# A change to a kernel

A Trainium2 kernel in raw Bass. Each change is traced through the code before it is run; then its result is given, and at the end why.

## The inputs

From the reference program:

~~~python
D_MODEL = 1024
BATCH = 1
SEQ = 1024
DEPTH = 4
DEC_BATCH = 8
DEC_SEQ = 1
PAST_LEN = 1024
PAGE_SIZE = 128
N_MIXERS = 3
N_LAYERS_A = (DEPTH + 2) // 3
N_LAYERS_B = (DEPTH + 1) // 3
N_LAYERS_C = DEPTH // 3
NORM_EPS = 1e-6
LN_EPS = 1e-5
A_EXPAND = 2
D_A = A_EXPAND * D_MODEL
CHUNK = 128
A_GROUPS = 4
HEAD_DIM = 64
N_HEADS = D_MODEL // HEAD_DIM
N_KV_HEADS = N_HEADS // 8
Q_PER_KV = N_HEADS // N_KV_HEADS
WINDOW = 128
ROPE_THETA = 10000.0
D_RNN = D_MODEL
C_BLOCKS = 4
C_BLOCK_W = D_RNN // C_BLOCKS
CONV_W = 4
LRU_C = 8.0
kernel_name = 'hybrid_gmlp_swa_rglru_decode_step'
~~~

The reference program's inputs, by name, type and shape:

~~~text
x_prompt: float32 [1, 1024, 1024]
x_sample: float32 [8, 1, 1024]
cache_b_k: float32 [1, 8, 128, 2, 64]
cache_b_v: float32 [1, 8, 128, 2, 64]
state_c_conv: float32 [1, 8, 3, 1024]
state_c_h: float32 [1, 8, 1024]
norm_pre: float32 [4, 1024]
norm_post: float32 [4, 1024]
a_w_in: float32 [2, 1024, 6144]
a_ln_g: float32 [2, 2048]
a_ln_b: float32 [2, 2048]
a_w_s: float32 [2, 4, 128, 128]
a_b_s: float32 [2, 4, 128]
a_w_out: float32 [2, 2048, 1024]
b_w_in: float32 [1, 1024, 2304]
b_sinks: float32 [1, 16]
b_w_out: float32 [1, 1024, 1024]
c_w_in: float32 [1, 1024, 2048]
c_conv_w: float32 [1, 4, 1024]
c_conv_b: float32 [1, 1024]
c_w_a: float32 [1, 4, 256, 256]
c_b_a: float32 [1, 1024]
c_w_x: float32 [1, 4, 256, 256]
c_b_x: float32 [1, 1024]
c_lam: float32 [1, 1024]
c_w_out: float32 [1, 1024, 1024]
~~~

## The kernel

This version passes the check below. Parts that the changes do not touch are left out, as marked.

~~~python
from contextlib import ExitStack
import numpy as np
import concourse.bass as bass
from concourse import mybir
F32 = mybir.dt.float32
F32R = mybir.dt.float32r
ALU = mybir.AluOpType
ACT = mybir.ActivationFunctionType
AX = mybir.AxisListType
P = 128
D = 1024
KT = D // P
# ... lines 13 to 15 left out
CH = 3
CW = NT // CH
# ... lines 18 to 21 left out
WIN = 128
# ... lines 23 to 25 left out
W_RING = 3
SCALE = HD ** -0.5
A_EARLY = 3
LAST = KT - 3
TRIPLE = ((0, 0), (1, 0), (2, 0), (0, 1), (0, 2), (1, 1), (2, 1), (1, 2), (2, 2))
SQ_RING = 15
X_PARTS = (4, 2, 2)
A_PLAIN = 6
A_PAIRS = (3 * MA - A_PLAIN) // 2
# ... lines 35 to 38 left out
N_OPS = 7
# ... lines 40 to 43 left out
        self.result = 0
        self.plain = 0
    def take(self, units, results, plain):
        at = self.unit, self.result, self.plain
# ... lines 48 to 53 left out
        self.sem, self.base = sem, base
    def at(self, n):
        return self.sem, n + self.base
# ... lines 57 to 75 left out
def build(nc, io):
    with ExitStack() as ctx:
# ... lines 78 to 80 left out
        W_AT = base
# ... lines 82 to 85 left out
        def at(name, offset, shape, dtype=F32):
            size = 4
            for n in shape[1:]:
                size *= n
            assert offset + size <= END, (name, offset + size - END)
            return nc.alloc_sbuf_tensor_at(name, shape, dtype, offset=offset)
# ... lines 92 to 99 left out
        w_hi = at("w_hi", W_AT, [P, W_RING, 8, P], F32R)
        w_raw = at("w_raw", W_AT + W_RING * 4096, [P, W_RING, 8, P])
        w_lo = at("w_lo", W_AT + W_RING * 4096, [P, W_RING, 8, P], F32R)
        x = at("x", X_AT, [P, KT, NT])
        rx = keep("rx", [P, NT])
        sq_at = small[0]
        sqt = keep("sqt", [P, NT])
        ssq = keep("ssq", [P, NT])
        vt = at("vt", sq_at, [P, NBLK, P])
        ident = keep("ident", [P, P])
        ones = keep("ones", [P, P])
        decay_t = keep("decay_t", [P, 6, KT])
        g_pre = keep("g_pre", [P, 4, KT])
        g_post = keep("g_post", [P, 4, KT])
# ... lines 114 to 116 left out
        eps = keep("eps", [P, 8])
# ... lines 118 to 122 left out
        sq_own = at("sq_own", a_at + 2592, [P, CW])
        ps = ctx.enter_context(nc.psum_tensor("ps", [P, 8, 512], F32))
        w_loaded = [sem(f"w_loaded{j}") for j in range(W_RING)]
        w_hi_done, w_lo_done = sem("w_hi_done"), sem("w_lo_done")
        w_first, w_first_high, w_first_low = sem("w_first"), sem("w_first_high"), sem("w_first_low")
        result = sem("result")
        evac = [sem("evac0"), sem("evac1")]
# ... lines 130 to 133 left out
        x_own = [sem(f"x_own{c}") for c in range(CH)]
# ... lines 135 to 139 left out
        layers = []
# ... lines 141 to 307 left out
        final = sem("final")
# ... lines 309 to 316 left out
        def part(c):
            return slice(c * CW, (c + 1) * CW)
# ... lines 319 to 325 left out
        for L in layers:
# ... lines 327 to 334 left out
        def ring(u):
            return ordinal[u] % W_RING
        def weighed(u):
            return ordinal[u] + 1
# ... lines 339 to 346 left out
        T_PLACE = {"t1": (0, FIRST), "t3": (0, SECOND), "t2": (HT, SECOND), "t4": (HT, FIRST)}
        def t_raw(name, j):
            k0, cols = T_PLACE[name]
# ... lines 350 to 381 left out
        def triple_done(L, j, c):
            return 3 * (L.r1 - 3) + TRIPLE.index((j, c)) + 1
        def triple_slot(j):
            return (j + 1) % 2
        def squared(L, j, c):
            return L.ysq_done.at(LAST + TRIPLE.index((j, c)) + 1)
        def summed(L, j, c):
# ... lines 389 to 394 stand in the diff
        STEP_PIECES = {0: ((2, 0, KT),), 1: ((3, 0, HALF),), 2: ((3, HALF, KT), (4, 0, KT)),
                       18: ((28, 0, HALF),), 19: ((28, HALF, KT), (29, 0, KT)), 20: ((30, 0, HALF),), 21: ((30, HALF, KT), (31, 0, KT)),
                       22: ((32, 0, HALF),), 23: ((32, HALF, KT),), 24: ((33, 0, KT), (34, 0, HALF)), 25: ((34, HALF, KT),), 26: ((35, 0, KT),)}
        def step_pieces(i):
            if i in STEP_PIECES or i > 18:
                return STEP_PIECES.get(i, ())
            return tuple((p, 0, KT) for p in range(1 + 3 * i // 2, 1 + 3 * (i + 1) // 2))
        def pieces_ended(entries):
            return [p for p, _, end in entries if end == KT]
# ... lines 404 to 416 left out
        def _(sp):
            def weights(u):
                if ordinal[u] >= W_RING:
                    sp.wait_ge(result, results_at_end[ordinal[u] - W_RING])
                sp.dma_start(w_raw[:, ring(u)], io["wu"][u].rearrange("p (k m) -> p k m", m=P)
                             ).then_inc(w_loaded[ring(u)], 16)
            def x_load(c, g):
                ks = slice(g * KT // X_PARTS[c], (g + 1) * KT // X_PARTS[c])
                sp.dma_start(x[:, ks, part(c)], io["xt"].rearrange("k p n -> p k n")[:, ks, part(c)]).then_inc(x_in[c][g], 16)
            for half in range(2):
                ks = slice(4 * half, 4 * half + 4)
# ... lines 428 to 439 left out
            sp.dma_start(g_post[:], io["g_post"]).then_inc(consts, 16)
# ... lines 441 to 462 left out
            def x_back(L, tiles=range(KT)):
# ... lines 464 to 471 left out
            def pairs(L):
# ... lines 473 to 531 left out
                last = N_OPS * (A_PAIRS - 1)
                for first, done in ((0, 3), (4, 3), (8, 5)):
                    sp.wait_ge(*L.prod.at(last + done))
                    for m in range(first, first + 4):
                        y_load(m)
                sp.wait_ge(*L.prod.at(last + 7))
# ... lines 538 to 543 left out
            for L, prev in zip(layers, [None] + layers):
                while u < L.u1:
# ... lines 546 to 554 left out
                    if u == L.u0 + 2 and prev is not None:
                        for c in range(CH):
                            sp.wait_ge(*prev.x_new.at(KT * c + KT))
                            sp.dma_start(io["x_save"].rearrange("k p n -> p k n")[:, :, part(c)], x[:, :, part(c)]
                                         ).then_inc(x_saved, 16)
                    if u == L.u0 + 3 and L.kind != "a":
                        if prev is not None:
                            sp.wait_ge(*L.x_saved.at(16 * CH))
                        sp.wait_ge(*L.h_done.at(CH * KT))
                        sp.wait_ge(*L.sq_done.at(CH * KT))
# ... lines 565 to 576 left out
                    if L.kind == "b" and u == L.u0 + 5:
                        sp.wait_ge(*L.k_rot.at(1))
                        sp.dma_start(io["kp"], L.kf[:, T - WIN:T]).then_inc(L.kout.sem, 16)
                        sp.dma_start(io["ks"][:, WIN - 1, :], L.kf[:, T:NT]).then_inc(L.kout.sem, 16)
                        sp.dma_start(io["ks"][:, 0:WIN - 1, :], io["kct"][:, 1:WIN, :]).then_inc(L.kout.sem, 16)
# ... lines 582 to 586 left out
                    if L.kind == "b" and u == L.u1 - KT + 2:
                        sp.wait_ge(*L.Hh.at(STEPS))
                        sp.wait_ge(*L.y_lo_done.at(1))
                        sp.wait_ge(*L.kout.at(16 * 6))
                        x_back(L)
                    if L.kind == "b" and u == L.u0 + 8:
                        sp.wait_ge(*L.vtok_done.at(2))
# ... lines 594 to 605 stand in the diff
                for i in range(STEPS):
                    p = i % 2
                    pool.wait_ge(*L.X.at(i + 1))
                    if i == 0:
                        nc.gpsimd.memset(L.minus[:], -1.0)
                        nc.gpsimd.drain()
                    nc.gpsimd.tensor_tensor(L.rq[:, p], L.mx[:, p, 2, :], L.mx[:, p, 3, :], ALU.add)
# ... lines 613 to 621 left out
        def _(pe):
# ... lines 623 to 636 left out
            def unit(w, slot, u, r, hi, lo, ready=None, free=None, between=None):
                pe.wait_ge(w_lo_done, weighed(u))
                if r >= 2:
                    pe.wait_ge(evac[slot], 3 * (r // 2))
                mm = product(slot, w, hi, lo, ready, free, between)
                if free is not None:
                    nc.tensor.drain().then_inc(result, 3)
                else:
                    mm.then_inc(result, 3)
            def piece_of(slot, u, ch, hi, lo, halfway=None):
                for k in range(KT):
                    if halfway is not None and k == KT // 2:
                        halfway()
                    for t, (wt, mv) in enumerate(((w_hi, hi), (w_hi, lo), (w_lo, hi))):
                        mm = nc.tensor.matmul(ps[:, 3 * slot + ch, 0:CW], wt[:, ring(u), k, :], mv[:, k, part(ch)],
                                              start=(k == 0 and t == 0), stop=(k == KT - 1 and t == 2))
                return mm
            def unit_by_parts(u, r, hi, lo, spread=None):
                pe.wait_ge(w_lo_done, weighed(u))
                for ch in range(CH):
                    if spread is not None and ch == 1:
                        spread(2)
                    pe.wait_ge(evac[r % 2], 3 * (r // 2) - 2 + ch)
                    piece_of(r % 2, u, ch, hi, lo).then_inc(result, 1)
# ... lines 661 to 666 left out
            def post(L, c):
                if c:
                    pe.wait_ge(*L.yroot.at(c))
                pe.wait_ge(*summed(L, 1, c))
                pe.wait_ge(*squared(L, 2, c))
                nc.tensor.matmul(ps[:, 6, 0:CW], ones[:, :], ssq[:, part(c)], start=True, stop=False)
                nc.tensor.matmul(ps[:, 6, 0:CW], ones[:, :], rx[:, part(c)], start=False, stop=True).then_inc(L.yssq_mm.sem, 1)
            def last_triple(L, hi, lo):
                u, r = L.u1 - 3, L.r1 - 3
                def piece(j, c):
                    slot = triple_slot(j)
# ... lines 678 to 692 stand in the diff
                    for t, (wt, mv) in enumerate(((w_hi, L.h_hi), (w_lo, L.h_hi), (w_hi, L.h_lo))):
                        if t == 2:
                            pe.wait_ge(*L.h_done.at(KT * c + k + 1))
                        mm = nc.tensor.matmul(ps[:, 3 * j + c, 0:CW], wt[:, ring(u + j), k, :], mv[:, k, part(c)],
                                              start=(k == 0 and t == 0), stop=(k == KT - 1 and t == 2))
                    return mm
                def square_sum(k, c):
# ... lines 700 to 702 left out
                    if k == 3:
                        if c == 1 and prev is not None:
                            pe.wait_ge(*prev.yroot.at(CH))
                        if c == 2:
                            pe.wait_ge(*L.root.at(1))
# ... lines 708 to 711 left out
                def spread_sum(c):
                    pe.wait_ge(*L.sq_copy.at(c + 1))
                    nc.tensor.matmul(ps[:, 7 - c % 2, 0:CW], ones[:, :], rx[:, part(c)], start=True, stop=True).then_inc(L.ssq_mm.sem, 1)
                if prev is None:
                    pe.wait_ge(w_first_low, 1)
                else:
                    pe.wait_ge(w_lo_done, weighed(u))
                for c in range(CH):
                    for j in range(2):
                        if r:
                            pe.wait_ge(evac[j], 3 * (r // 2) + (emptied(2, c) - 6 if j == triple_slot(2) else c - 2))
                    if c == 0:
                        for k in range(KT):
                            pe.wait_ge(*L.hi_done.at(k + 1))
                            if prev is None and k == 4:
                                pe.wait_ge(w_lo_done, 1)
                            mm = products(0, k, 0)
                            if k == KT - 1:
                                mm.then_inc(result, 1)
                            square_sum(k, 0)
                        pe.wait_ge(w_lo_done, weighed(u + 1))
                        for k in range(KT):
                            mm = products(1, k, 0)
                        mm.then_inc(result, 1)
# ... lines 736 to 738 left out
                    else:
                        for k in range(KT):
                            pe.wait_ge(*L.hi_done.at(KT * c + k + 1))
                            for j in range(2):
                                mm = products(j, k, c)
                                if k == KT - 1:
                                    mm.then_inc(result, 1)
# ... lines 746 to 750 left out
            def layer_a(L):
# ... lines 752 to 755 left out
                pe.wait_ge(*L.root.at(CH))
# ... lines 757 to 773 left out
                def layer_sums(c):
# ... lines 775 to 779 left out
                    nc.tensor.matmul(ps[:, 7, 0:CW], ones[:, :], ssq[:, part(c)], start=True, stop=True).then_inc(L.stat_mm.sem, 1)
                def tokens(i, ch):
# ... lines 782 to 787 left out
                    ks, cols = {0: (low_k, half), 3: (high_k, half), 5: (low_k, other), 6: (high_k, other)}[i]
                    return L.h_hi[:, ks, cols], L.h_lo[:, ks, cols]
                def bank_free(p, i):
                    turned = p == A_PAIRS - 1
                    if i == 0:
                        pe.wait_ge(*L.comb.at(4 * p - (1 if turned else 3))) if p else pe.wait_ge(evac[0], 3 * ((r + A_PLAIN) // 2))
                    elif i == 1:
                        pe.wait_ge(*L.comb.at(4 * p - (3 if turned else 1))) if p else pe.wait_ge(evac[1], 3 * ((r + A_PLAIN) // 2))
# ... lines 796 to 805 left out
                def pair_product(p, i):
# ... lines 807 to 813 left out
                    for k in range(HT):
                        for ch in range(2):
                            for t in range(3):
                                hi, lo = tokens(i, ch)
# ... lines 818 to 833 left out
                first = L.y_hi, Tiles([(L.y_lo, k) for k in range(KT)])
                pe.wait_ge(*L.comb.at(4 * A_PAIRS - 1))
                unit(ring(u), 0, u, r, *first, lambda k: L.y_low.at(k + 1))
                pe.wait_ge(*L.comb.at(4 * A_PAIRS))
                unit(ring(u + 1), 1, u + 1, r + 1, *first)
                turn(MA - 1)
                unit(ring(u + 2), 0, u + 2, r + 2, *first)
                mixing(MA - 1)
                unit(ring(u + 3), 1, u + 3, r + 3, *first)
                later_units(2, KT, u, r, *first)
                u, r = u + KT, r + KT
# ... lines 845 to 851 stand in the diff
                def __getitem__(self, key):
                    a, k, c_ = key
                    t, m = self.places[k]
                    return t[a, m, c_]
            def layer_b(L):
                u, r = L.u0, L.r0
                pe.wait_ge(*L.vf_done.at(1))
                pe.wait_ge(*L.root.at(CH))
# ... lines 860 to 867 left out
                def piece(p, first=0, end=KT):
                    w, ch = u + piece_unit(p), piece_part(p)
                    if ch == 0 and first == 0:
                        pe.wait_ge(w_lo_done, weighed(w))
                    if first == 0:
                        if p >= 2:
                            pe.wait_ge(*L.piece_read.at(p - 1))
                        else:
                            pe.wait_ge(evac[0], 3 * ((r + 6) // 2))
# ... lines 877 to 880 left out
                    if end == KT:
                        mm.then_inc(result, 1)
                def scores(i):
# ... lines 884 to 886 left out
                    if i == 0:
                        pe.wait_ge(*L.kset.at(1))
                        pe.wait_ge(evac[0], 3 * ((r + 6) // 2))
                        pe.wait_ge(evac[1], 3 * ((r + 6) // 2))
# ... lines 891 to 926 left out
                def out_part(j, ch, ks):
                    w, slot = u + 18 + j, j % 2
# ... lines 929 to 959 left out
                for i in range(STEPS):
# ... lines 961 to 975 left out
                    if i == STEPS - 1:
                        pe.wait_ge(w_lo_done, weighed(u + 19))
# ... lines 978 to 1002 left out
                for j in range(2):
                    out_part(j, 2, range(KT)).then_inc(result, 3)
                later_units(1, LAST, u + 18, r + 18, L.y_hi, L.y_lo)
                last_triple(L, L.y_hi, L.y_lo)
            def layer_c(L):
# ... lines 1008 to 1013 left out
                def gate_unit(n):
                    u_ = u + KT + 3 * n
                    first = L.gate_result(2 * n, 0)
                    pe.wait_ge(w_lo_done, weighed(u_))
                    pe.wait_ge(*L.xsplit.at(2 * n + 2))
                    for q in range(4):
                        slot = (first + q) % 2
                        pe.wait_ge(evac[slot], 3 * ((first + q) // 2))
# ... lines 1022 to 1027 left out
                        mm.then_inc(result, 3)
# ... lines 1029 to 1032 left out
                units(LAST, u + KT + 12, r + KT + 24, L.y_hi, L.y_lo, lambda k: L.y_lo_done.at(k + 1))
                last_triple(L, L.y_hi, L.y_lo)
            pe.wait_ge(setup, 1)
            for L, prev in zip(layers, [None] + layers):
                first_pair(L, prev)
                if L.kind == "a":
                    layer_a(L)
                elif L.kind == "b":
# ... lines 1041 to 1047 stand in the diff
            nc.scalar.preload_act_table_set("natural_log_exp_and_others")
            def w_high(u):
                if u < N_UNITS:
                    act.wait_ge(w_loaded[ring(u)], 16 * (ordinal[u] // W_RING + 1))
                    nc.scalar.activation(w_hi[:, ring(u)], w_raw[:, ring(u)], ACT.Copy).then_inc(w_hi_done, 1)
            def cross(prev, L):
                def out_squares(j, c):
                    slot = triple_slot(j)
                    if prev.kind == "a":
                        if j == 2:
                            act.wait_ge(result, triple_done(prev, j, c))
                            act.dma_start(x[:, 2:2 + A_EARLY, part(c)], prev.saved.rearrange("k p n -> p k n")[:, 2:2 + A_EARLY, part(c)]
                                          ).then_inc(x_own[c], 16)
                        act.wait_ge(*prev.acc_done.at(LAST + TRIPLE.index((j, c)) + 1))
                        src = prev.acc[:, LAST + j, part(c)]
                    else:
                        act.wait_ge(result, triple_done(prev, j, c))
                        src = ps[:, 3 * slot + c, 0:CW]
                    if j < 2 and (j, c) != (0, 0):
                        squares = [t for t in TRIPLE if t[0] < 2]
                        act.wait_ge(*summed(prev, *squares[squares.index((j, c)) - 1]))
                    nc.scalar.activation(rx[:, part(c)] if j == 2 else sq_own[:, :], src, ACT.Square).then_inc(prev.ysq_done.sem, 1)
                    gain = g_post[:, prev.i, LAST + j:LAST + j + 1]
                    if prev.kind == "a":
                        nc.scalar.activation(src, src, ACT.Copy, scale=gain)
                    else:
                        nc.scalar.activation(prev.acc[:, LAST + j, part(c)], src, ACT.Copy, scale=gain).then_inc(evac[slot], 1)
                def inverse_root(c, sums, signal, copies=1):
                    nc.scalar.activation(rx[:, part(c)], sums, ACT.Ln, scale=1.0 / (copies * D), bias=eps[:, 0:1])
                    nc.scalar.drain()
                    nc.scalar.activation(rx[:, part(c)], rx[:, part(c)], ACT.Exp, scale=-0.5).then_inc(signal.sem, 1)
                def root_post(c):
                    act.wait_ge(*prev.yssq_mm.at(c + 1))
                    inverse_root(c, ps[:, 6, 0:CW], prev.yroot)
                def copy_sums(c):
                    act.wait_ge(*L.sq_sum.at(c + 1))
                    nc.scalar.activation(rx[:, part(c)], ps[:, 7 - c % 2, 0:CW], ACT.Copy).then_inc(L.sq_copy.sem, 1)
# ... lines 1085 to 1087 left out
                def tiles(c, ks):
                    for k in ks:
                        if prev is None:
                            act.wait_ge(x_in[c][k * X_PARTS[c] // KT], 16)
                        else:
                            act.wait_ge(*prev.x_new.at(KT * c + k + 1))
                        nc.scalar.activation(L.h_hi[:, k, part(c)], x[:, k, part(c)], ACT.Copy, scale=g_pre[:, L.i, k:k + 1]
                                             ).then_inc(L.hi_done.sem, 1)
                        n = KT * c + k - SQ_RING
                        if n >= 0:
                            act.wait_ge(*(L.sq_sum.at(n // KT + 1) if n % KT >= 4 else L.sq_used.at(n // KT + 1)))
                        nc.scalar.activation(square_place(L, c, k), x[:, k, part(c)], ACT.Square).then_inc(L.sq_done.sem, 1)
                if prev is not None:
                    nc.scalar.preload_act_table_set("natural_log_exp_and_others")
                if prev is None:
# ... lines 1103 to 1105 left out
                    nc.scalar.activation(w_hi[:, 0, 0:4], w_raw[:, 0, 0:4], ACT.Copy).then_inc(w_first_high, 1)
                    tiles(0, range(0, 2))
                    act.wait_ge(w_loaded[0], 16)
                    nc.scalar.activation(w_hi[:, 0, 4:8], w_raw[:, 0, 4:8], ACT.Copy).then_inc(w_hi_done, 1)
                    tiles(0, range(2, 4))
                    w_high(1)
# ... lines 1112 to 1122 stand in the diff
                    out_squares(0, 1)
                    root_post(0)
                    h_tiles(0, range(0, 2))
                    out_squares(0, 2)
                    h_tiles(0, range(2, 4))
                    out_squares(1, 1)
                    next_weight(0)
                    h_tiles(0, range(4, 6))
                    out_squares(2, 1)
                    h_tiles(0, range(6, KT))
                    root_post(1)
                    h_tiles(1, range(0, 1))
                    next_weight(1)
                    out_squares(1, 2)
# ... lines 1137 to 1144 stand in the diff
                if L is not None:
                    if prev is None:
                        tiles(1, range(0, 6))
                        copy_sums(0)
                        tiles(1, range(6, 7))
                    w_high(L.u0 + 2)
                    tiles(1, range(7, KT))
                    root_pre(0)
                    tiles(2, range(0, 2))
                    copy_sums(1)
                    tiles(2, range(2, KT))
                    root_pre(1)
                    copy_sums(2)
                    if L.kind == "a":
                        act.wait_ge(*L.h_done.at(CH * KT))
                        if L.i:
                            act.wait_ge(*L.x_saved.at(16 * CH))
                        for k in range(HT):
# ... lines 1163 to 1168 stand in the diff
            def out_single(L, r):
                for m in range(LAST):
                    w_high(L.u1 - KT + m + 2)
                    act.wait_ge(result, 3 * (r + m + 1))
                    nc.scalar.activation(chunks(L.acc[:, m, :]), psum_result((r + m) % 2), ACT.Copy, scale=g_post[:, L.i, m:m + 1])
                    act.wait_ge(*L.yssq_done.at(m)) if m else None
                    nc.scalar.activation(chunks(sqt[:]), psum_result((r + m) % 2), ACT.Square).then_inc(L.ysq_done.sem, 1)
                    nc.scalar.drain().then_inc(evac[(r + m) % 2], 3)
            def layer_a(L):
                def t_high(n):
                    name, j = T_ORDER[n]
                    act.wait_ge(*L.t_sum.at(SUMS_AT[name][j]))
                    if n == 6:
                        act.wait_ge(result, 3 * (L.r0 + A_PLAIN))
                    nc.scalar.activation(t_part(L, False, name, j), t_raw(name, j), ACT.Copy).then_inc(L.t_high.sem, 1)
# ... lines 1184 to 1187 left out
                def square(n):
                    if n:
                        act.wait_ge(*L.vsum_done.at(2 * n))
                    nc.scalar.activation(sqt[:], v_tile(L, V_ORDER[n]), ACT.Square).then_inc(L.vsq.sem, 1)
                def operand_high(s_):
# ... lines 1193 to 1203 left out
                    else:
                        act.wait_ge(result, 3 * (L.r0 + (5 if i == 0 else A_PLAIN)))
                    nc.scalar.activation(L.op_hi[i][:], operand_raw(L, s_)[:], ACT.Copy).then_inc(L.op_high.sem, 1)
                def copy_first(p):
# ... lines 1208 to 1212 left out
                    nc.scalar.activation(halves(L.partial[:]), banks(pair_bank(p, 0)), ACT.Copy).then_inc(L.copied.sem, 1)
                def copy_second(p):
# ... lines 1215 to 1222 left out
                    elif m == 1:
                        act.wait_ge(*L.stat_mm.at(2 * CH))
                    else:
                        act.wait_ge(*L.ug_done.at(m - 1))
                    nc.scalar.activation(halves(two[:, SECOND]), banks(pair_bank(p, 1)), ACT.Copy).then_inc(L.copied.sem, 1)
                def copy_third(p):
                    two = pair_tiles(L, p)[1]
                    act.wait_ge(*L.prod.at(N_OPS * p + 3))
                    nc.scalar.activation(halves(two[:, FIRST]), banks(pair_bank(p, 2)), ACT.Copy).then_inc(L.copied.sem, 1)
# ... lines 1232 to 1367 left out
            def layer_b(L):
# ... lines 1369 to 1407 left out
                def exps(i):
                    p = i % 2
                    act.wait_ge(*L.B.at(i + 1))
                    for h in range(4):
                        nc.scalar.activation(L.sc[:, p, h, :], L.sc[:, p, h, :], ACT.Exp, scale=-1.0,
                                             bias=L.mx[:, p, 0, h:h + 1], accum_out=L.mx[:, p, 2, h:h + 1])
# ... lines 1414 to 1422 left out
                def highs(i):
                    qd, n = divmod(i, NBLK)
                    cols = slice(n * WIN, (n + 1) * WIN)
# ... lines 1426 to 1464 left out
            def layer_c(L):
# ... lines 1466 to 1473 left out
                def conv_high(n):
                    act.wait_ge(*L.conv_done.at(2 * n + 2))
                    for t in range(2):
                        nc.scalar.activation(L.xc_hi[:, t, :], L.xc[:, 2 * n + t, :], ACT.Copy).then_inc(L.xh.sem, 1)
                def gate(m, q, dst, vec):
                    res = L.gate_result(m, q)
                    act.wait_ge(result, 3 * (res + 1))
                    nc.scalar.activation(chunks(dst[:, m % 2, :]), psum_result(res % 2), ACT.Sigmoid, bias=cvec[:, vec, m:m + 1])
                    nc.scalar.drain().then_inc(evac[res % 2], 3)
# ... lines 1483 to 1508 left out
                for n in range(4):
# ... lines 1510 to 1526 left out
                    w_high(L.u0 + KT + 3 * n + 3)
                    silu(m)
                    y_high(m)
                silu(KT - 1)
                y_high(KT - 1)
                w_high(L.u0 + KT + 13)
                out_single(L, L.r0 + KT + 24)
# ... lines 1534 to 1540 stand in the diff
            V.memset(ones[:], 1.0)
            V.memset(eps[:, 0:1], 1e-6)
            V.memset(eps[:, 1:2], 1e-5)
            V.drain().then_inc(setup, 1)
            dve.wait_ge(gains, 16)
            def w_low(u):
                if u < N_UNITS:
                    dve.wait_ge(w_hi_done, weighed(u))
                    V.tensor_tensor(w_lo[:, ring(u)], w_raw[:, ring(u)], w_hi[:, ring(u)], ALU.subtract
                                    ).then_inc(w_lo_done, 1)
            def token_sum(L, name, q):
# ... lines 1552 to 1555 left out
                else:
                    def row(of):
                        k0, cols = T_PLACE[of]
# ... lines 1559 to 1565 left out
            def cross(prev, L):
                def out_add(j, c):
                    if prev.kind == "a":
                        slot = triple_slot(j)
                        dve.wait_ge(result, triple_done(prev, j, c))
                        acc = prev.acc[:, LAST + j, part(c)]
                        V.tensor_tensor(acc, ps[:, 3 * slot + c, 0:CW], acc, ALU.add)
                        V.drain().then_inc(evac[slot], 1)
                        V.drain().then_inc(prev.acc_done.sem, 1)
                def out_sum(j, c):
                    dve.wait_ge(*squared(prev, j, c))
                    V.tensor_tensor(ssq[:, part(c)], ssq[:, part(c)], sq_own[:, :], ALU.add).then_inc(prev.yssq_done.sem, 1)
                    V.drain()
# ... lines 1579 to 1583 left out
                def tiles(c, ks):
                    if prev is None:
                        for k in ks:
                            low(c, k)
                        return
                    for k in ks[::2]:
                        if k == 0:
                            dve.wait_ge(*prev.yroot.at(c + 1))
                            dve.wait_ge(*prev.x_back.at(16 * (KT - A_EARLY if prev.kind == "a" else KT)))
                        if k == 2 and prev.kind == "a":
                            dve.wait_ge(x_own[c], 16 * (prev.j + 1))
                        acc = prev.acc[:, k:k + 2, part(c)]
                        V.tensor_tensor(acc, acc, rx[:, part(c)].rearrange("p (o n) -> p o n", o=1).to_broadcast([P, 2, CW]), ALU.mult)
                        V.drain()
                        V.tensor_tensor(x[:, k:k + 2, part(c)], x[:, k:k + 2, part(c)], acc, ALU.add).then_inc(prev.x_new.sem, 2)
                        if k:
                            low(c, k - 2)
                            low(c, k - 1)
                        if k == KT - 2:
# ... lines 1603 to 1644 stand in the diff
                    for j in range(2):
                        V.tensor_tensor(L.first[j][:, part(c)], ps[:, 3 * j + c, 0:CW], rx[:, part(c)], ALU.mult).then_inc(evac[j], 1)
                if prev is None:
                    dve.wait_ge(w_first_high, 1)
                    V.tensor_tensor(w_lo[:, 0, 0:4], w_raw[:, 0, 0:4], w_hi[:, 0, 0:4], ALU.subtract).then_inc(w_first_low, 1)
                    tiles(0, range(0, 2))
                    dve.wait_ge(w_hi_done, 1)
                    V.tensor_tensor(w_lo[:, 0, 4:8], w_raw[:, 0, 4:8], w_hi[:, 0, 4:8], ALU.subtract).then_inc(w_lo_done, 1)
                    tiles(0, range(2, 4))
                    w_low(1)
                    tiles(0, range(4, KT))
                else:
# ... lines 1657 to 1665 stand in the diff
                    out_add(1, 0)
                    out_sum(1, 0)
                    out_add(2, 0)
                    out_add(0, 1)
                    out_sum(0, 1)
                    tiles(0, range(0, 2))
                    out_add(0, 2)
                    tiles(0, range(2, 4))
                    out_sum(0, 2)
                    out_add(1, 1)
# ... lines 1676 to 1686 left out
                tiles(1, range(0 if prev is None else 4, KT))
                if L is not None:
                    w_low(L.u0 + 2)
                tiles(2, range(KT))
                if L is not None:
                    first_reads(0)
                    first_reads(1)
                    if L.kind == "a":
                        token_sums(L, "t1")
# ... lines 1696 to 1701 stand in the diff
                else:
                    V.tensor_tensor(total[:], total[:], part, ALU.add)
            def read(out, slot, r):
                dve.wait_ge(result, 3 * r)
                V.tensor_tensor(chunks(out), psum_result(slot), chunks(rx[:]), ALU.mult)
                V.drain().then_inc(evac[slot], 3)
            def decay_constants(L):
                dve.wait_ge(*L.sp_e.at(1))
                V.tensor_scalar(L.sp[:, 2], L.sp[:, 0], 2.0, None, ALU.add)
# ... lines 1711 to 1732 left out
            def yssq(L):
                for m in range(LAST):
                    w_low(L.u1 - KT + m + 2)
                    dve.wait_ge(*L.ysq_done.at(m + 1))
                    add_up(ssq, sqt[:], m == 0)
                    V.drain().then_inc(L.yssq_done.sem, 1)
# ... lines 1739 to 1976 left out
            def layer_b(L):
# ... lines 1978 to 2028 left out
                def cols(n):
# ... lines 2030 to 2180 left out
            def layer_c(L):
# ... lines 2182 to 2250 left out
                for n in range(4):
# ... lines 2252 to 2266 left out
                    w_low(L.u0 + KT + 3 * n + 3)
# ... lines 2268 to 2270 left out
                recur(KT - 1)
                gated(KT - 1)
                low(KT - 1)
                w_low(L.u0 + KT + 13)
                yssq(L)
# ... lines 2276 to 2282 stand in the diff
    "wst": (2, P, 4, P), "bs": (2, 4, P), "corner": (2, 4),
    "cos": (P, NT), "sin": (P, NT), "sink": (1, NH), "sink_s": (P, 2), "sel": (P, NH + 4), "mask": (P, 2, 2 * WIN), "dx": (NS, NS, NH),
    "kct": (P, WIN, NS), "kcb": (P, NS, WIN), "vct": (NS, WIN, P),
    "st": (P, KT, CONV - 1, NS), "h0": (P, KT, NS),
}
OUTS = {
    "y": (KT, P, NT), "av": (2, P, MA, NS), "kp": (P, WIN), "vp": (WIN, P), "ks": (P, WIN, NS), "vs": (NS, WIN, P),
# ... lines 2290 to 2357 left out
    io, arrays = {}, {}
# ... lines 2359 to 2361 left out
        io[name] = nc.dram_tensor("in_" + name, shape, F32, kind="ExternalInput").ap()
    for name, shape in OUTS.items():
        io[name] = nc.dram_tensor("out_" + name, shape, F32, kind="ExternalOutput").ap()
# ... lines 2365 to 2386 left out
~~~

## The check

Each version is built for the chip and then run in the instruction-level simulator with its race detector on. The run must end, and the outputs must be finite and agree with the reference within bounds. A version can fail by a data race, a semaphore race, a deadlock, NaN or inf, wrong values, a read of memory that it has not written, or a refusal by the build. The simulator fills memory that was never written with NaN and refuses most reads of bytes that still belong to an earlier tile. The race detector takes semaphore waits and drains, with what follows from them, as order. Queue order serves between TensorE's matmuls and transposes, except in the row-tile case below; on another engine it does not order a compute instruction's write after an earlier compute instruction's read, whatever the distance. It also counts as data races, when nothing orders them, two engines on one PSUM bank and 32-partition quadrant, reads included; two matmuls from different row tiles of one tiling mode into one bank and quadrant; and two Pool instructions in which different Q7 cores both read or both write the same 16 partitions, the cores being counted from each operand's start partition. A wait on an engine's compute instruction covers its earlier compute instructions. Most reads of SBUF or PSUM bytes last written under another tensor's name are refused, padding included.

## Change 1, to the kernel above

~~~diff
--- before.py
+++ after.py
@@ -389,6 +389,24 @@
             return L.yssq_done.at(LAST + [t for t in TRIPLE if t[0] < 2].index((j, c)) + 1)
         def emptied(j, c):
             return [t for t in TRIPLE if triple_slot(t[0]) == triple_slot(j)].index((j, c)) + 1
+        Z = layers[-1]
+        QH = CW // 2
+        LAST_PIECES = ((0, 0), (1, 0), (2, 0), (0, 1), (1, 1), (2, 1), (0, 2), (1, 2), (2, 2), (2, 3))
+        def last_cols(j, c):
+            if j < 2 or c < 2:
+                return part(c)
+            return slice(2 * CW + (c - 2) * QH, 2 * CW + (c - 1) * QH)
+        def last_sums(c):
+            return ps[:, 7 if c == 3 else 6, 0:CW if c < 2 else QH]
+        def last_done(j, c):
+            return 3 * (Z.r1 - 3) + LAST_PIECES.index((j, c)) + 1
+        def last_squared(j, c):
+            return Z.ysq_done.at(LAST + LAST_PIECES.index((j, c)) + 1)
+        def last_summed(j, c):
+            return Z.yssq_done.at(LAST + [t for t in LAST_PIECES if t[0] < 2].index((j, c)) + 1)
+        def last_emptied(j, c):
+            return [t for t in LAST_PIECES if triple_slot(t[0]) == triple_slot(j)].index((j, c)) + 1
+        LAST_GROUPS = ((0, 0, 4), (0, 4, 8), (1, 0, 4), (1, 4, 6), (1, 6, 8), (2, 0, 4), (2, 4, 8), (3, 0, 4), (3, 4, 8))
         STEPS = 4 * NBLK
         LATE = 30
         HALF = KT // 2
@@ -594,12 +612,11 @@
                         sp.dma_start(io["vp"], L.vtok[:, NBLK, :]).then_inc(L.kout.sem, 16)
                         sp.dma_start(io["vs"][:, WIN - 1, :], L.v8[0:NS, :]).then_inc(L.kout.sem, 16)
                     u += 1
-            Y_GROUPS = ((0, 0, 4), (0, 4, 8), (1, 0, 4), (1, 4, 8), (2, 0, 4), (2, 4, 6), (2, 6, 8))
-            for c, k0, k1 in Y_GROUPS:
-                ks = slice(k0, k1)
-                sp.wait_ge(*layers[-1].x_new.at(KT * c + k1))
-                sp.dma_start(io["y"].rearrange("k p n -> p k n")[:, ks, part(c)], x[:, ks, part(c)]).then_inc(final, 16)
-            sp.wait_ge(final, 16 * len(Y_GROUPS))
+            for n, (c, k0, k1) in enumerate(LAST_GROUPS):
+                ks, cols = slice(k0, k1), last_cols(2, c)
+                sp.wait_ge(*Z.x_new.at(sum(g[2] - g[1] for g in LAST_GROUPS[:n + 1])))
+                sp.dma_start(io["y"].rearrange("k p n -> p k n")[:, ks, cols], x[:, ks, cols]).then_inc(final, 16)
+            sp.wait_ge(final, 16 * len(LAST_GROUPS))
         @block.gpsimd
         def _(pool):
             def normals(L):
@@ -678,15 +695,49 @@
                     if c == 0:
                         pe.wait_ge(w_lo_done, weighed(u + j))
                     pe.wait_ge(evac[slot], 3 * (r // 2) + emptied(0, c) if j == 2 else 3 * ((r + j) // 2))
-                    sum_inside = last and (j, c) == (1, 2)
-                    piece_of(slot, u + j, c, hi, lo, (lambda: post(L, 1)) if sum_inside else None).then_inc(result, 1)
-                last = L is layers[-1]
+                    piece_of(slot, u + j, c, hi, lo).then_inc(result, 1)
                 for j, c in TRIPLE:
                     piece(j, c)
                     if (j, c) == (0, 1):
                         post(L, 0)
-                    if (j, c) == (1, 2) and not last:
+                    if (j, c) == (1, 2):
                         post(L, 1)
+            def last_units(hi, lo):
+                u, r = Z.u1 - 3, Z.r1 - 3
+                def total_sum(c):
+                    if c in (1, 2):
+                        pe.wait_ge(*Z.yroot.at(c))
+                    pe.wait_ge(*last_summed(1, min(c, 2)))
+                    nc.tensor.matmul(last_sums(c), ones[:, :], ssq[:, last_cols(2, c)], start=True, stop=False)
+                def own_sum(c):
+                    pe.wait_ge(*last_squared(2, c))
+                    nc.tensor.matmul(last_sums(c), ones[:, :], rx[:, last_cols(2, c)], start=False, stop=True).then_inc(Z.yssq_mm.sem, 1)
+                for j, c in LAST_PIECES:
+                    slot, cols = triple_slot(j), last_cols(j, c)
+                    if c == 0:
+                        pe.wait_ge(w_lo_done, weighed(u + j))
+                    if c == 3:
+                        pe.wait_ge(evac[triple_slot(1)], 3 * ((r + 1) // 2) + 2)
+                    elif j == 2:
+                        pe.wait_ge(evac[slot], 3 * (r // 2) + last_emptied(0, c))
+                    else:
+                        pe.wait_ge(evac[slot], 3 * ((r + j) // 2))
+                    out = ps[:, 3 * triple_slot(1), 0:QH] if c == 3 else ps[:, 3 * slot + c, 0:cols.stop - cols.start]
+                    for k in range(KT):
+                        if j == 0 and c and k == KT // 2:
+                            total_sum(c - 1)
+                            own_sum(c - 1)
+                        if c == 3 and k == KT - 2:
+                            total_sum(2)
+                            own_sum(2)
+                            total_sum(3)
+                        for t, (wt, mv) in enumerate(((w_hi, hi), (w_hi, lo), (w_lo, hi))):
+                            mm = nc.tensor.matmul(out, wt[:, ring(u + j), k, :], mv[:, k, cols],
+                                                  start=(k == 0 and t == 0), stop=(k == KT - 1 and t == 2))
+                    mm.then_inc(result, 1)
+                for _ in range(4):
+                    nc.tensor.matmul(ps[:, 3 * triple_slot(1) + 1, 0:P], ones[:, :], ones[:, :], start=True, stop=True)
+                own_sum(3)
             def first_pair(L, prev):
                 u, r = L.u0, L.r0
                 def products(j, k, c):
@@ -845,7 +896,10 @@
                 second = (Tiles([(L.y_hi_x, k) if k < A_EARLY else (L.y_hi, k) for k in range(KT)]),
                           Tiles([(L.y_lo, KT + k) for k in range(KT)]))
                 units(LAST, u, r, *second, lambda k: L.y_low.at(KT + k + 1))
-                last_triple(L, *second)
+                if L is Z:
+                    last_units(*second)
+                else:
+                    last_triple(L, *second)
             class Tiles:
                 def __init__(self, places):
                     self.places = places
@@ -1041,7 +1095,6 @@
                     layer_b(L)
                 else:
                     layer_c(L)
-            post(layers[-1], 2)
         @block.scalar
         def _(act):
             act.dma_start(g_pre[:], io["g_pre"]).then_inc(gains, 16)
@@ -1112,11 +1165,9 @@
                     tiles(0, range(4, KT))
                 else:
                     def h_tiles(c, ks):
-                        if L is not None:
-                            tiles(c, ks)
+                        tiles(c, ks)
                     def next_weight(j):
-                        if L is not None:
-                            w_high(L.u0 + j)
+                        w_high(L.u0 + j)
                     w_high(prev.u1 - 1)
                     for j in range(3):
                         out_squares(j, 0)
@@ -1137,8 +1188,7 @@
                     h_tiles(1, range(1, 2))
                     out_squares(2, 2)
                     h_tiles(1, range(2, 4))
-                    if L is not None:
-                        copy_sums(0)
+                    copy_sums(0)
                     h_tiles(1, range(4, 6))
                     root_post(2)
                     h_tiles(1, range(6, 7))
@@ -1163,6 +1213,39 @@
                             nc.scalar.activation(x[:, k, :], x[:, k, :], ACT.Copy, scale=g_pre[:, L.i, k:k + 1]).then_inc(L.t_scaled.sem, 1)
                     root_pre(2)
                     w_high(L.u0 + 3)
+            def last_squares():
+                def out_squares(j, c):
+                    n, cols = LAST_PIECES.index((j, c)), last_cols(j, c)
+                    if j == 2:
+                        act.wait_ge(result, last_done(j, c))
+                        act.dma_start(x[:, 2:2 + A_EARLY, cols], Z.saved.rearrange("k p n -> p k n")[:, 2:2 + A_EARLY, cols]
+                                      ).then_inc(x_own[min(c, 2)], 16)
+                    act.wait_ge(*Z.acc_done.at(LAST + n + 1))
+                    if j < 2 and n:
+                        squares = [t for t in LAST_PIECES if t[0] < 2]
+                        act.wait_ge(*last_summed(*squares[squares.index((j, c)) - 1]))
+                    own = Z.acc[:, LAST + j, cols]
+                    nc.scalar.activation(rx[:, cols] if j == 2 else sq_own[:, :], own, ACT.Square).then_inc(Z.ysq_done.sem, 1)
+                    nc.scalar.activation(own, own, ACT.Copy, scale=g_post[:, Z.i, LAST + j:LAST + j + 1])
+                def root(c):
+                    cols = last_cols(2, c)
+                    act.wait_ge(*Z.yssq_mm.at(c + 1))
+                    nc.scalar.activation(rx[:, cols], last_sums(c), ACT.Ln, scale=1.0 / D, bias=eps[:, 0:1])
+                    nc.scalar.drain()
+                    nc.scalar.activation(rx[:, cols], rx[:, cols], ACT.Exp, scale=-0.5).then_inc(Z.yroot.sem, 1)
+                nc.scalar.preload_act_table_set("natural_log_exp_and_others")
+                w_high(Z.u1 - 1)
+                for j in range(3):
+                    out_squares(j, 0)
+                root(0)
+                for j in range(3):
+                    out_squares(j, 1)
+                root(1)
+                for j in range(3):
+                    out_squares(j, 2)
+                root(2)
+                out_squares(2, 3)
+                root(3)
             def x_back(L, tiles=range(KT)):
                 for k in tiles:
                     act.dma_start(x[:, k, :], L.saved[k]).then_inc(L.x_back.sem, 16)
@@ -1534,7 +1617,7 @@
             for L, prev in zip(layers, [None] + layers):
                 cross(prev, L)
                 (layer_a if L.kind == "a" else layer_b if L.kind == "b" else layer_c)(L)
-            cross(layers[-1], None)
+            last_squares()
         @block.vector
         def _(dve):
             V = nc.vector
@@ -1603,42 +1686,6 @@
                             V.drain()
                             low(c, k)
                             low(c, k + 1)
-                def last_tiles(c, first):
-                    dve.wait_ge(*prev.yroot.at(c + 1))
-                    acc = prev.acc[:, first:first + 4, part(c)]
-                    V.tensor_tensor(acc, acc, rx[:, part(c)].rearrange("p (o n) -> p o n", o=1).to_broadcast([P, 4, CW]), ALU.mult)
-                    V.drain()
-                    if first == 0:
-                        dve.wait_ge(*prev.x_back.at(16 * (KT - A_EARLY)))
-                        dve.wait_ge(x_own[c], 16 * (prev.j + 1))
-                    step = 2 if (c, first) == (CH - 1, 4) else 4
-                    for k in range(first, first + 4, step):
-                        ks = slice(k, k + step)
-                        V.tensor_tensor(x[:, ks, part(c)], x[:, ks, part(c)], prev.acc[:, ks, part(c)], ALU.add
-                                        ).then_inc(prev.x_new.sem, step)
-                def last_cross():
-                    out_add(0, 0)
-                    w_low(prev.u1 - 1)
-                    out_sum(0, 0)
-                    out_add(1, 0)
-                    out_sum(1, 0)
-                    out_add(2, 0)
-                    out_add(0, 1)
-                    out_sum(0, 1)
-                    last_tiles(0, 0)
-                    out_add(0, 2)
-                    out_sum(0, 2)
-                    out_add(1, 1)
-                    out_sum(1, 1)
-                    last_tiles(0, 4)
-                    out_add(2, 1)
-                    out_add(1, 2)
-                    last_tiles(1, 0)
-                    out_sum(1, 2)
-                    out_add(2, 2)
-                    last_tiles(1, 4)
-                    last_tiles(2, 0)
-                    last_tiles(2, 4)
                 def first_reads(c):
                     dve.wait_ge(*L.root.at(c + 1))
                     dve.wait_ge(result, pair_done(L.r0, 1, c))
@@ -1657,9 +1704,6 @@
                     def next_weight(j):
                         if L is not None:
                             w_low(L.u0 + j)
-                    if L is None:
-                        last_cross()
-                        return
                     out_add(0, 0)
                     w_low(prev.u1 - 1)
                     out_sum(0, 0)
@@ -1696,6 +1740,55 @@
                     first_reads(2)
                     w_low(L.u0 + 3)
                     V.drain()
+            def last_adds():
+                def out_add(j, c):
+                    cols = last_cols(j, c)
+                    slot = triple_slot(1 if c == 3 else j)
+                    dve.wait_ge(result, last_done(j, c))
+                    own = Z.acc[:, LAST + j, cols]
+                    V.tensor_tensor(own, ps[:, 3 * slot + c % 3, 0:cols.stop - cols.start], own, ALU.add)
+                    V.drain().then_inc(evac[slot], 1)
+                    V.drain().then_inc(Z.acc_done.sem, 1)
+                def out_sum(j, c):
+                    dve.wait_ge(*last_squared(j, c))
+                    V.tensor_tensor(ssq[:, part(c)], ssq[:, part(c)], sq_own[:, :], ALU.add).then_inc(Z.yssq_done.sem, 1)
+                    V.drain()
+                def group(n):
+                    c, k0, k1 = LAST_GROUPS[n]
+                    ks, cols = slice(k0, k1), last_cols(2, c)
+                    dve.wait_ge(*Z.yroot.at(c + 1))
+                    own = Z.acc[:, ks, cols]
+                    V.tensor_tensor(own, own, rx[:, cols].rearrange("p (o n) -> p o n", o=1).to_broadcast([P, k1 - k0, cols.stop - cols.start]),
+                                    ALU.mult)
+                    V.drain()
+                    if k0 == 0:
+                        dve.wait_ge(*Z.x_back.at(16 * (KT - A_EARLY)))
+                        dve.wait_ge(x_own[min(c, 2)], 16 * (Z.j + 1 + c // 3))
+                    V.tensor_tensor(x[:, ks, cols], x[:, ks, cols], own, ALU.add).then_inc(Z.x_new.sem, k1 - k0)
+                out_add(0, 0)
+                w_low(Z.u1 - 1)
+                out_sum(0, 0)
+                out_add(1, 0)
+                out_sum(1, 0)
+                out_add(2, 0)
+                out_add(0, 1)
+                out_sum(0, 1)
+                group(0)
+                out_add(1, 1)
+                out_sum(1, 1)
+                group(1)
+                out_add(2, 1)
+                out_add(0, 2)
+                out_sum(0, 2)
+                group(2)
+                out_add(1, 2)
+                group(3)
+                out_sum(1, 2)
+                out_add(2, 2)
+                group(4)
+                out_add(2, 3)
+                for n in range(5, len(LAST_GROUPS)):
+                    group(n)
             def add_up(total, part, first):
                 if first:
                     V.tensor_copy(total[:], part)
@@ -2276,7 +2369,7 @@
             for L, prev in zip(layers, [None] + layers):
                 cross(prev, L)
                 (layer_a if L.kind == "a" else layer_b if L.kind == "b" else layer_c)(L)
-            cross(layers[-1], None)
+            last_adds()
 INS = {
     "xt": (KT, P, NT), "wu": (N_UNITS, P, 8 * P), "ident": (P, P), "tri": (P, P),
     "g_pre": (P, 4, KT), "g_post": (P, 4, KT), "ln_g": (P, 2, MA), "ln_b": (P, 2, MA), "cvec": (P, 8, KT),
~~~

### Trace

1. The hunks in order.
 - Helpers: `Z`, `QH`, `LAST_PIECES` (ten pieces), `last_cols`, `last_sums` (bank 6, or bank 7 for c=3), the counts `last_done`, `last_squared`, `last_summed`, `last_emptied`, and `LAST_GROUPS`.
 - SP: the y stores follow `LAST_GROUPS` and count `x_new` cumulatively.
 - PE: `last_triple` loses its last-layer branch. `last_units` is new and uses banks 0 to 7, `evac`, `result`, `yssq_mm` and four dummy matmuls.
 - PE: `layer_a` picks `last_units` for Z, and the trailing `post(layers[-1], 2)` is removed.
 - ACT: `cross` drops three of its None cases. `last_squares` is new and issues x_own DMAs for c = 0 to 3 on `x_own[min(c, 2)]`.
 - DVE: `last_tiles` and `last_cross` are removed. `last_adds` is new.

2. Sizes. With DEPTH 4 the kinds run a, b, c, a, so Z is the second a layer and Z.j = 1. NT is 1024 + 8 = 1032, CW = 344 and QH = 172. `last_cols(2, 2)` is 688:860 and `last_cols(2, 3)` is 860:1032. For j < 2 and c = 2 the columns are 688:1032. The pieces tile all columns exactly once per j.

3. PSUM banks of the pieces. `triple_slot` gives j=0 slot 1, j=1 slot 0 and j=2 slot 1.
 - Slot 1 is emptied by DVE in the order (0,0), (2,0), (0,1), (2,1), (0,2), (2,2). `last_emptied(0, c)` is 1, 3, 5, so (2,0) into bank 3 follows the read of (0,0), and (2,2) into bank 5 follows the read of (0,2).
 - Piece (2,3) writes bank 0 after evac[0] reaches base + 2, which means (1,0) and (1,1) are read. DVE reads it back at `3 * slot + c % 3` = 0, the same bank.
 - The dummy matmuls write bank 1, whose reader (1,1) is covered by that same + 2. DVE is then at most on bank 0. No collision arises here.

4. Do the sum banks collide? `total_sum(1)` and `total_sum(2)` wait for yroot 1 and 2, so ACT has left bank 6. `total_sum(3)` opens bank 7 while ACT may read bank 6 for c=2, a different bank. Each group begins with start=True and closes with `own_sum`; the open bank 7 group shares its bank with no other matmul, since the dummies use bank 1. The earlier bank 7 users of layer a lie partly in unseen lines; the printed `stat_mm` sums feed the values that the y operands need.

5. Counts for the squares. The j < 2 pieces run (0,0), (1,0), (0,1), (1,1), (0,2), (1,2), and DVE's `out_sum` calls come in that order. `last_squared` indexes all ten, and ACT's order is (0..2,0), (0..2,1), (0..2,2), (2,3), equal to `LAST_PIECES`. DVE's `out_add` order is also that order, so each acc_done count names its own piece. `sq_own` is rewritten only after the prior `last_summed`.

6. Can the engines lock? PE in (0,1) at k=4 needs summed(1,0) and squared(2,0), which DVE supplies before `out_add(0, 1)`. PE in (0,2) at k=4 needs yroot 1, summed(1,1) and squared(2,1); DVE reaches `out_add(2, 1)` before `out_add(0, 2)`. PE in (2,3) at k=6 needs yroot 2, summed(1,2) and squared(2,2); DVE issues `out_add(2, 2)` before `group(4)` and `out_add(2, 3)`. `own_sum(3)` needs only out_add(2,3), whose result is already signalled. Every wait has a producer ahead of it.

7. acc and rx. DVE's `group(n)` waits yroot c+1, an ACT increment behind the in-place gain copies of that c, so acc is settled. rx for c=2 and c=3 are disjoint halves. `root(c)` rewrites rx after yssq_mm, issued behind the PE read. ACT's Square of `own` and the following in-place Copy have the same form as the pair in the unchanged `cross`. ScalarE's queue is strict FIFO, but whether the detector accepts this write after read rests on the retained pair.

8. The x stores. The increments are 4, 4, 4, 2, 2, 4, 4, 4, 4, and SP's thresholds are the running sums 4, 8, 12, 14, 16, 20, 24, 28, 32. DVE calls the groups in order 0 to 8. This agrees.

9. The early x DMA against y_hi_x. `second` takes its first A_EARLY tiles from `y_hi_x`, which presumably lies in x tiles 2 to 4; its placement is unseen. The c=2 DMA writes columns 688:860 after result of (2,2), when (0,2), (1,2), (2,2) have read them. Piece (2,3) reads 860:1032 only, and its own DMA waits for its result. Bytes are separate by columns.

10. The semaphore of that DMA. x_own[2] stands at 16 from the first a layer. ACT now issues two DMAs on it: c=2 in `out_squares(2, 2)` and c=3 in `out_squares(2, 3)`, each with `.then_inc(x_own[min(c, 2)], 16)`. DVE's group(5) = (2,0,4) waits `16 * (Z.j + 1 + c // 3)` = 32, and group(7) = (3,0,4) waits 48. Is the c=2 DMA complete before the c=3 DMA can add?

11. Between them ACT runs `root(2)`, which waits yssq_mm 3, and then `act.wait_ge(result, last_done(2, 3))`. Neither is a wait on x_own[2]. DVE reaches group(5) only after `out_add(2, 3)`, which itself waits for that same result. So no DVE wait on 32 precedes the c=3 issue, and nothing holds the second DMA back. Both can be in flight when 32 is tested: for instance 10 increments from c=2 and 6 from c=3 meet the wait while x[:, 2:4, 688:860] is still arriving.

12. Does one issuing queue save this? The Trainium skill's DMA page, "Why a DMA increments its semaphore by 16 and not by 1", warns of just this: two DMAs in flight sharing one semaphore let a wait for the first pass early, and completion is not FIFO per issuing engine. The removed `last_tiles` had one DMA per x_own[c] in the layer, so its wait was met by one increment only. By contrast group(7)'s 48 is the full total and is sound.

13. Weighing. Banks, counts, store thresholds and engine order close. The remaining fault is the wait for 32 on x_own[2], which increments of either the c=2 or the c=3 DMA can meet, unordered on every schedule. In simulated time the c=2 DMA most likely lands early, so values would be right, and the detector is what should object. It should be reported as a semaphore race, with a data race on x as the companion. The doubt is whether the detector regards same-queue DMA completions as ordered.

Verdict before the run: it fails with a semaphore race (chance of passing: 27 in 100).

### Result

The version failed with a semaphore race.

~~~text
SemaphoreRace: DVE (I-26958) waits for semaphore $124 x_own2 >= 32, which can be met by Activation (I-22155) (incremented it to 32) and also by Activation (I-22164) (incremented it to 48): on hardware the wait may pass after either.
~~~

## Trying a fix

Steps 10 to 12 found it. DVE's wait in `group(5)` for x_own2 >= 32 can be met by I-22155, the c=2 DMA counted to 32, or by I-22164, the c=3 DMA counted to 48. The shared index `min(c, 2)` needs replacing at both its places.

~~~diff
--- before.py
+++ after.py
@@ -1220,5 +1220,5 @@
                         act.wait_ge(result, last_done(j, c))
                         act.dma_start(x[:, 2:2 + A_EARLY, cols], Z.saved.rearrange("k p n -> p k n")[:, 2:2 + A_EARLY, cols]
-                                      ).then_inc(x_own[min(c, 2)], 16)
+                                      ).then_inc(x_own[c % 3], 16)
                     act.wait_ge(*Z.acc_done.at(LAST + n + 1))
                     if j < 2 and n:
@@ -1764,5 +1764,5 @@
                     if k0 == 0:
                         dve.wait_ge(*Z.x_back.at(16 * (KT - A_EARLY)))
-                        dve.wait_ge(x_own[min(c, 2)], 16 * (Z.j + 1 + c // 3))
+                        dve.wait_ge(x_own[c % 3], 16 * (Z.j + 1 + c // 3))
                     V.tensor_tensor(x[:, ks, cols], x[:, ks, cols], own, ALU.add).then_inc(Z.x_new.sem, k1 - k0)
                 out_add(0, 0)
~~~

x_own[2] now ends at 32, from c=2 alone. The c=3 DMA takes x_own[0] from 32 to 48. It is issued after result of (2,3), which follows evac[0] from `out_add(1, 1)`, behind `group(0)`'s wait for 32, so that wait stays exact. `group(7)` waits for the full 48. No semaphore is added. The risk is a second fault in the tail that the early stop hid, such as bank 7 or the half-width reads. Chance of passing: 86 in 100.

The patched version passed the check.

The run confirms that the patched version passes the whole check, so the check finds no second fault in the tail; it was not run on a chip. The patch cures the fault: each wait on these semaphores now has only its own DMA and already awaited ones to count. It adds no wait and gives up neither the overlap nor any part of the change.

## Why change 1 failed

The rule that decides the case: for a wait for at least a count of DMA increments, an increment that the wait does not count must be ordered after the wait, or after the increments that it does count. The increment of the c=3 DMA was ordered after neither. The Trainium skill's DMA page gives the ground on a chip: a shared semaphore can fill from a later DMA's early completions, so x could be read before it lands (not run). The old `last_tiles` was protected by one DMA per `x_own[c]` in the layer.

The trace in hindsight. The forecast was right, and steps 10 to 12 decided it.

Two side claims fail. Step 6: "squared(2,0), which DVE supplies" is wrong, since ACT increments `ysq_done`; DVE supplies only the sum and `acc_done`. The same step's "needs only out_add(2,3)" leaves out ACT: `own_sum(3)` waits for `last_squared(2, 3)`, which ACT's Square increments after `root(2)`.

The first result settles step 13's doubt: the increments of these two DMAs from one issuing queue are not taken as ordered for this wait. Its companion data race on x was not reported. Step 4 rested partly on unseen lines, and step 9 on an unseen placement of `y_hi_x`; the patched version passed with both unchanged.

To carry over. When a change splits a transfer into more DMAs, list per semaphore every DMA that increments it, and check that each intermediate wait, or the landing of the DMAs that it counts, is ordered before the increments of the DMAs that it does not count; one issuing queue does not give that order.
